# MoBA attention scores: q and k split into high and low float32r parts, three matmul passes per score tile

A Trainium2 kernel in Tile, reviewed for correctness before it was run.

## The reference

~~~python
import math
import jax, jax.numpy as jnp
from jax import lax
import numpy as np
D_MODEL = 1024
BATCH = 1
SEQ = 512
DEPTH = 1
GLA_HEADS = 4
GLA_DK = 256
GLA_DV = 512
GLA_HK = GLA_DK // GLA_HEADS
GLA_HV = GLA_DV // GLA_HEADS
GLA_LOWRANK = 16
GLA_TAU = 16.0
GLA_CHUNK = 64
MOBA_HEADS = 8
MOBA_HD = 64
MOBA_W = MOBA_HEADS * MOBA_HD
MOBA_BLOCK = 256
MOBA_TOPK = 3
MOBA_QCHUNK = 64
SC_W = 512
CONV_W = 3
N_BRANCH = 3
D_FF = 2816
EPS = 1e-6
IN_SPLITS = (GLA_DK, GLA_DK, GLA_DV, GLA_DV, GLA_LOWRANK,
             MOBA_W, MOBA_W, MOBA_W,
             SC_W, SC_W, SC_W,
             N_BRANCH * D_MODEL)
IN_COLS = sum(IN_SPLITS)
kernel_name = "hybrid_gla_moba_shortconv_convffn"
def rmsnorm(x, g):
    xf = x.astype(jnp.float32)
    y = xf * lax.rsqrt(jnp.mean(xf * xf, axis=-1, keepdims=True) + EPS)
    return (y * g.astype(jnp.float32)).astype(x.dtype)
def split_cols(z, sizes):
    out, start = [], 0
    for s in sizes:
        out.append(z[..., start:start + s])
        start += s
    return out
def alibi_slopes(n_heads):
    return 2.0 ** (-8.0 * (jnp.arange(n_heads, dtype=jnp.float32) + 1.0) / n_heads)
def causal_dwconv(x, w):
    c = x.shape[-1]
    return lax.conv_general_dilated(
        x, w[:, None, :].astype(x.dtype), window_strides=(1,), padding=[(CONV_W - 1, 0)],
        dimension_numbers=('NWC', 'WIO', 'NWC'), feature_group_count=c)
def gla_mixer(q, k, v, r, lr, w_lr2, b_lr, g_norm):
    bsz, t_len, _ = q.shape
    nc = t_len // GLA_CHUNK
    f32 = jnp.float32
    log_a = jax.nn.log_sigmoid((lr @ w_lr2 + b_lr).astype(f32)) / GLA_TAU
    def heads(t, hd):
        return t.astype(f32).reshape(bsz, nc, GLA_CHUNK, GLA_HEADS, hd).transpose(1, 0, 3, 2, 4)
    qc = heads(q, GLA_HK) * (GLA_HK ** -0.5)
    kc = heads(k, GLA_HK)
    vc = heads(v, GLA_HV)
    ac = heads(log_a, GLA_HK)
    causal = jnp.tril(jnp.ones((GLA_CHUNK, GLA_CHUNK), dtype=bool))
    def step(state, inp):
        qb, kb, vb, ab = inp
        bcum = jnp.cumsum(ab, axis=-2)
        diff = bcum[..., :, None, :] - bcum[..., None, :, :]
        decay = jnp.exp(jnp.where(causal[:, :, None], diff, -jnp.inf))
        att = jnp.einsum('bhid,bhjd,bhijd->bhij', qb, kb, decay)
        o = att @ vb + jnp.einsum('bhid,bhde->bhie', qb * jnp.exp(bcum), state)
        blast = bcum[..., -1:, :]
        state = (jnp.exp(blast[..., 0, :])[..., None] * state
                 + jnp.einsum('bhjd,bhje->bhde', kb * jnp.exp(blast - bcum), vb))
        return state, o
    s0 = jnp.zeros((bsz, GLA_HEADS, GLA_HK, GLA_HV), f32)
    _, o = lax.scan(step, s0, (qc, kc, vc, ac))
    o = o.transpose(1, 0, 3, 2, 4).reshape(bsz, t_len, GLA_HEADS, GLA_HV)
    o = rmsnorm(o, g_norm).reshape(bsz, t_len, GLA_DV) * jax.nn.silu(r.astype(f32))
    return o.astype(q.dtype)
def moba_mixer(q, k, v):
    bsz, t_len, _ = q.shape
    f32 = jnp.float32
    nb = -(-t_len // MOBA_BLOCK)
    tp = nb * MOBA_BLOCK
    nq = t_len // MOBA_QCHUNK
    ksel = min(MOBA_TOPK, nb)
    def heads(t):
        return t.astype(f32).reshape(bsz, t_len, MOBA_HEADS, MOBA_HD).transpose(0, 2, 1, 3)
    qh = heads(q) * (MOBA_HD ** -0.5)
    pad = ((0, 0), (0, 0), (0, tp - t_len), (0, 0))
    kp = jnp.pad(heads(k), pad)
    vp = jnp.pad(heads(v), pad)
    kblk = kp.reshape(bsz, MOBA_HEADS, nb, MOBA_BLOCK, MOBA_HD)
    vblk = vp.reshape(bsz, MOBA_HEADS, nb, MOBA_BLOCK, MOBA_HD)
    kmean = jnp.mean(kblk, axis=3)
    slopes = alibi_slopes(MOBA_HEADS)[None, :, None, None]
    bi = jnp.arange(bsz)[:, None, None, None]
    hi = jnp.arange(MOBA_HEADS)[None, :, None, None]
    offs = jnp.arange(MOBA_BLOCK)
    def one_chunk(c):
        t0 = c * MOBA_QCHUNK
        qc = lax.dynamic_slice_in_dim(qh, t0, MOBA_QCHUNK, axis=2)
        tpos = t0 + jnp.arange(MOBA_QCHUNK)
        n_own = t0 // MOBA_BLOCK
        gate = jnp.einsum('bhqd,bhnd->bhqn', qc, kmean)
        gate = jnp.where(jnp.arange(nb) < n_own, gate, -jnp.inf)
        _, sel = lax.top_k(gate, ksel)
        sel_valid = sel < n_own
        kg = kblk[bi, hi, sel]
        vg = vblk[bi, hi, sel]
        s_sel = jnp.einsum('bhqd,bhqksd->bhqks', qc, kg)
        spos = sel[..., None] * MOBA_BLOCK + offs
        s_sel = s_sel - slopes[..., None] * (tpos[:, None, None] - spos).astype(f32)
        s_sel = jnp.where(sel_valid[..., None], s_sel, -jnp.inf)
        s_sel = s_sel.reshape(bsz, MOBA_HEADS, MOBA_QCHUNK, ksel * MOBA_BLOCK)
        k_own = lax.dynamic_slice_in_dim(kp, n_own * MOBA_BLOCK, MOBA_BLOCK, axis=2)
        v_own = lax.dynamic_slice_in_dim(vp, n_own * MOBA_BLOCK, MOBA_BLOCK, axis=2)
        dist = (tpos[:, None] - (n_own * MOBA_BLOCK + offs)[None, :])
        s_own = jnp.einsum('bhqd,bhsd->bhqs', qc, k_own)
        s_own = jnp.where(dist >= 0, s_own - slopes * dist.astype(f32), -jnp.inf)
        p = jax.nn.softmax(jnp.concatenate([s_sel, s_own], axis=-1), axis=-1)
        p_sel = p[..., :ksel * MOBA_BLOCK].reshape(bsz, MOBA_HEADS, MOBA_QCHUNK, ksel, MOBA_BLOCK)
        p_own = p[..., ksel * MOBA_BLOCK:]
        return (jnp.einsum('bhqks,bhqksd->bhqd', p_sel, vg)
                + jnp.einsum('bhqs,bhsd->bhqd', p_own, v_own))
    o = lax.map(one_chunk, jnp.arange(nq))
    o = o.transpose(1, 2, 0, 3, 4).reshape(bsz, MOBA_HEADS, t_len, MOBA_HD)
    return o.transpose(0, 2, 1, 3).reshape(bsz, t_len, MOBA_W).astype(q.dtype)
def setup_inputs(seed: int = 0) -> dict:
    key = jax.random.key(seed)
    ks = jax.random.split(key, 20)
    L = DEPTH
    nrm = jax.random.normal
    def gain(k_):
        return 1.0 + 0.01 * nrm(k_, (L, D_MODEL), jnp.float32)
    return {
        "x": nrm(ks[0], (BATCH, SEQ, D_MODEL), jnp.float32),
        "g_mix_pre": gain(ks[1]),
        "w_in": nrm(ks[2], (L, D_MODEL, IN_COLS), jnp.float32) * D_MODEL ** -0.5,
        "gla_w_lr2": nrm(ks[3], (L, GLA_LOWRANK, GLA_DK), jnp.float32) * GLA_LOWRANK ** -0.5,
        "gla_b_lr": 0.1 * nrm(ks[4], (L, GLA_DK), jnp.float32),
        "gla_norm": 1.0 + 0.01 * nrm(ks[5], (L, GLA_HV), jnp.float32),
        "sc_conv_w": nrm(ks[6], (L, CONV_W, SC_W), jnp.float32) * CONV_W ** -0.5,
        "w_br_gla": nrm(ks[7], (L, GLA_DV, D_MODEL), jnp.float32) * GLA_DV ** -0.5,
        "w_br_moba": nrm(ks[8], (L, MOBA_W, D_MODEL), jnp.float32) * MOBA_W ** -0.5,
        "w_br_sc": nrm(ks[9], (L, SC_W, D_MODEL), jnp.float32) * SC_W ** -0.5,
        "w_out": nrm(ks[10], (L, D_MODEL, D_MODEL), jnp.float32) * D_MODEL ** -0.5,
        "g_mix_post": gain(ks[11]),
        "g_ffn_pre": gain(ks[12]),
        "ffn_w_up": nrm(ks[13], (L, D_MODEL, 2 * D_FF), jnp.float32) * D_MODEL ** -0.5,
        "ffn_conv_w": nrm(ks[14], (L, CONV_W, 2 * D_FF), jnp.float32) * CONV_W ** -0.5,
        "ffn_conv_b": 0.01 * nrm(ks[15], (L, 2 * D_FF), jnp.float32),
        "ffn_w_down": nrm(ks[16], (L, D_FF, D_MODEL), jnp.float32) * D_FF ** -0.5,
        "g_ffn_post": gain(ks[17]),
    }
def reference(x, g_mix_pre, w_in, gla_w_lr2, gla_b_lr, gla_norm, sc_conv_w, w_br_gla, w_br_moba,
              w_br_sc, w_out, g_mix_post, g_ffn_pre, ffn_w_up, ffn_conv_w, ffn_conv_b, ffn_w_down,
              g_ffn_post):
    bsz, t_len, _ = x.shape
    for l in range(DEPTH):
        h = rmsnorm(x, g_mix_pre[l])
        (gq, gk, gv, gr, glr, mq, mk, mv, sb, sc, sx, glog) = split_cols(h @ w_in[l], IN_SPLITS)
        br_a = gla_mixer(gq, gk, gv, gr, glr, gla_w_lr2[l], gla_b_lr[l], gla_norm[l])
        br_b = moba_mixer(mq, mk, mv)
        br_c = sb * causal_dwconv(sc * sx, sc_conv_w[l])
        gates = jax.nn.sigmoid(glog.astype(jnp.float32)).reshape(bsz, t_len, N_BRANCH, D_MODEL)
        merged = (gates[..., 0, :] * (br_a @ w_br_gla[l])
                  + gates[..., 1, :] * (br_b @ w_br_moba[l])
                  + gates[..., 2, :] * (br_c @ w_br_sc[l])).astype(x.dtype)
        x = x + rmsnorm(merged @ w_out[l], g_mix_post[l])
        h = rmsnorm(x, g_ffn_pre[l])
        u = causal_dwconv(h @ ffn_w_up[l], ffn_conv_w[l]) + ffn_conv_b[l]
        u_gate, u_up = u[..., :D_FF], u[..., D_FF:]
        y = (jax.nn.silu(u_gate) * u_up) @ ffn_w_down[l]
        x = x + rmsnorm(y, g_ffn_post[l])
    return x
_first_inputs = setup_inputs
def setup_inputs(seed=0):
    import zlib
    import numpy as np
    out = dict(_first_inputs(seed))
    spreads = {}
    factors = {'g_mix_pre': 3.433,
     'gla_b_lr': 3.178,
     'gla_norm': 8.0,
     'g_mix_post': 6.889,
     'g_ffn_pre': 6.942,
     'ffn_conv_b': 6.78,
     'g_ffn_post': 8.0}
    for name, (base, spread) in spreads.items():
        noise = np.random.default_rng([zlib.crc32(name.encode()), seed]).standard_normal(out[name].shape)
        drawn = base * np.exp(spread * noise) if base else spread * noise
        out[name] = __import__('jax').numpy.asarray(drawn.astype(out[name].dtype))
    for name, factor in factors.items():
        out[name] = (out[name] * factor).astype(out[name].dtype)
    return out
_narrow_inputs = setup_inputs
def setup_inputs(seed=0):
    out = dict(_narrow_inputs(seed))
    wider = {'gla_norm': 10.04,
     'g_mix_post': 5.13,
     'g_ffn_pre': 6.06,
     'ffn_conv_b': 5.94,
     'g_ffn_post': 8.54}
    for name, times in wider.items():
        mean = out[name].mean()
        out[name] = (mean + times * (out[name] - mean)).astype(out[name].dtype)
    return out
_drawn_inputs = setup_inputs
def setup_inputs(seed=0):
    import zlib
    import numpy as np
    out = dict(_drawn_inputs(seed))
    spreads = {}
    factors = {}
    for name, (base, spread) in spreads.items():
        noise = np.random.default_rng([zlib.crc32(name.encode()), seed]).standard_normal(out[name].shape)
        drawn = base * np.exp(spread * noise) if base else spread * noise
        out[name] = __import__('jax').numpy.asarray(drawn.astype(out[name].dtype))
    for name, factor in factors.items():
        out[name] = (out[name] * factor).astype(out[name].dtype)
    return out
~~~

## The kernel before

This version passed the check below.

~~~python
from contextlib import ExitStack, nullcontext
from itertools import islice
import concourse.bass as bass
import concourse.tile as tile
from concourse import mybir
from concourse._compat import with_exitstack
F32 = mybir.dt.float32
F32R = mybir.dt.float32r
U32 = mybir.dt.uint32
AF = mybir.ActivationFunctionType
OP = mybir.AluOpType
AX = mybir.AxisListType
P = 128
T = 512
NT = 4
D = 1024
KD = 8
FF = 2816
KF = 22
EPS = 1e-6
C_GQ, C_GK, C_GV, C_GR, C_LR = 0, 256, 512, 1024, 1536
C_MQ, C_MK, C_MV = 1552, 2064, 2576
C_SB, C_SC, C_SX, C_GT = 3088, 3600, 4112, 4624
_TC = {"schedule_with_timeline_sim": True}
NOSYNC = mybir.DependencyInfo(mybir.DependencyClass.NoSync, mybir.DependencyReason.DATA)
@with_exitstack
def hybrid_layer(ctx: ExitStack, tc: tile.TileContext, x, g_mix_pre, w_in, gla_w_lr2, gla_b_lr,
                 gla_norm, sc_conv_w, w_br_gla, w_br_moba, w_br_sc, w_out, g_mix_post, g_ffn_pre,
                 ffn_w_up, ffn_conv_w, ffn_conv_b, ffn_w_down, g_ffn_post, out):
    nc = tc.nc
    x, out = x[0], out[0]
    w_in, w_lr2, w_out = w_in[0], gla_w_lr2[0], w_out[0]
    w_up, w_down = ffn_w_up[0], ffn_w_down[0]
    def pool(name, bufs=1, **kw):
        return tc.alloc_tile_pool(name=name, bufs=bufs, **kw)
    cp = pool("const")
    sp = pool("small", bufs=8)
    wp = pool("weights")
    rw = pool("raw_weights", bufs=2, side="right")
    ctx.enter_context(tc.manual_schedule(engines={nc.tensor.engine}))
    pp = pool("psum", bufs=4, space=bass.MemoryType.PSUM)
    cnt = [0]
    def nm(s):
        cnt[0] += 1
        return f"{s}_{cnt[0]}"
    def psum(tag="side"):
        return pp.tile([P, 512], F32, tag=tag, name=nm("ps"), bufs=3 if tag == "main" else 5)
    flip = [0]
    def psum_any():
        flip[0] += 1
        return psum("main" if flip[0] % 8 in (1, 3, 5) else "side")
    def after(ins, earlier, why):
        tc.add_manual_dep(ins.ins, earlier.ins.name, NOSYNC, reason=why)
    def load_w(src, shape):
        raw = rw.tile([P, 2176], F32, tag="raw", name=nm("raw"))
        n = 1
        for s in shape:
            n *= s
        v = raw[:, :n].rearrange("p (a b) -> p a b", a=shape[0])
        nc.sync.dma_start(v, src)
        return v
    def split_w(src, a, b, home=None):
        with tc.high_priority():
            if home is None:
                home = [wp.tile([P, 1088], F32R, tag=tag, name=nm(tag), bufs=5) for tag in ("whi", "wlo")]
            hv, lv = [z[:, :a * b].rearrange("p (a b) -> p a b", a=a) for z in home]
            ins = nc.scalar.activation(hv, src, AF.Copy)
            if first_splits:
                after(ins, first_splits.pop(), "the start's own copies come first")
            nc.vector.tensor_tensor(lv, src, hv.bitcast(F32), op=OP.subtract)
        return hv, lv
    first_splits = []
    def mm3(ps, terms, start=True, stop=True):
        first = last = None
        n = len(terms)
        for i, (lh, ll, rh, rl) in enumerate(terms):
            for j, (l, r) in enumerate(((lh, rh), (lh, rl), (ll, rh))):
                last = nc.tensor.matmul(ps, l, r, start=start and i == 0 and j == 0,
                                        stop=stop and i == n - 1 and j == 2)
                first = first or last
        return first, last
    def mm3c(ps, terms):
        n = len(terms)
        for i in range(0, n, 4):
            mm3(ps, terms[i:i + 4], start=i == 0, stop=i + 4 >= n)
            yield
    class Stream:
        def __init__(self, gen):
            self.gen, self.marks, self.over = gen, set(), False
        def step(self):
            try:
                m = next(self.gen)
                if m is not None:
                    self.marks.add(m)
                    self.step()
            except StopIteration:
                self.over = True
        def beside(self, side):
            for n in side:
                if isinstance(n, str):
                    while n not in self.marks:
                        assert not self.over, n
                        self.step()
                else:
                    for _ in range(n):
                        self.step()
        def finish(self):
            while not self.over:
                self.step()
    def bcast_row(g):
        return bass.AP(tensor=g.tensor, offset=g.offset, ap=[[0, P], [1, D]])
    def rstd(ss, n, inv):
        ms = sp.tile([P, n], F32, tag="ms", name=nm("ms"))
        nc.vector.tensor_scalar(ms, ss, inv, EPS, OP.mult, OP.add)
        r = sp.tile([P, n], F32, tag="rs", name=nm("rs"))
        nc.gpsimd.tensor_tensor(r, ms, mhalf[:, :n], op=OP.pow)
        return r
    ident = cp.tile([P, P], F32, name="ident")
    nc.gpsimd.iota(ident, pattern=[[1, P]], base=0, channel_multiplier=-1,
                   allow_small_or_imprecise_dtypes=True)
    nc.vector.tensor_scalar(ident, ident, 0.0, None, op0=OP.is_equal)
    mhalf = cp.tile([P, 4], F32, name="mhalf")
    nc.vector.memset(mhalf, -0.5)
    hp = pool("hT")
    hh = hp.tile([P, KD, T], F32R, name="hh")
    hl = hp.tile([P, KD, T], F32R, name="hl")
    last_hi = [None]
    st = pool("start", bufs=2, side="right")
    def squares(xt, pl):
        ss = sp.tile([P, 1], F32, tag="ss", name=nm("ss"))
        h = pl.tile([P, D], F32, tag="h", name=nm("h"))
        nc.scalar.activation(h, xt, AF.Square, accum_out=ss)
        return ss, h
    def normed(xt, g, pl):
        ss, h = squares(xt, pl)
        r = rstd(ss, 1, 1.0 / D)
        nc.vector.scalar_tensor_tensor(h, xt, r, g, op0=OP.mult, op1=OP.mult)
        return h
    def transposed_scaled(h, t, between=(None, None)):
        for b in range(2):
            ps = psum()
            for i in range(4):
                k = 4 * b + i
                nc.tensor.transpose(ps[:, i * P:(i + 1) * P], h[:, k * P:(k + 1) * P], ident)
            ts_ = slice(t * P, (t + 1) * P)
            for i in range(4):
                k = 4 * b + i
                last_hi[0] = nc.scalar.activation(hh[:, k, ts_], ps[:, i * P:(i + 1) * P], AF.Copy,
                                                  scale=gcol[:, k:k + 1])
            if between[b]:
                between[b]()
            for i in range(4):
                k = 4 * b + i
                nc.vector.scalar_tensor_tensor(hl[:, k, ts_], ps[:, i * P:(i + 1) * P], gcol[:, k:k + 1],
                                               hh[:, k, ts_].bitcast(F32), op0=OP.mult, op1=OP.subtract)
    def transposed_split(h, th, tl, t, ps_):
        for b in range(2):
            ps = ps_()
            for i in range(4):
                k = 4 * b + i
                nc.tensor.transpose(ps[:, i * P:(i + 1) * P], h[:, k * P:(k + 1) * P], ident)
            pv = ps.rearrange("p (k t) -> p k t", k=4)
            hv = th[:, 4 * b:4 * b + 4, t * P:(t + 1) * P]
            lv = tl[:, 4 * b:4 * b + 4, t * P:(t + 1) * P]
            nc.scalar.activation(hv, pv, AF.Copy)
            nc.vector.tensor_tensor(lv, pv, hv.bitcast(F32), OP.subtract)
    def load_v(u):
        raw = rw.tile([P, 2176], F32, tag="raw", name=nm("vraw"))
        n = 272 if u else 256
        rv = raw[:, :8 * n].rearrange("p (k c) -> p k c", k=KD)
        c = C_GV + 256 * (1 - u)
        if u:
            nc.scalar.dma_start(rv[:, :, 256:], w_in[:, C_LR:C_LR + 16].rearrange("(k p) c -> p k c", p=P))
        for k in (0, 4):
            nc.sync.dma_start(rv[:, k:k + 4, :256],
                              w_in[k * P:(k + 4) * P, c:c + 256].rearrange("(k p) c -> p k c", p=P))
        return rv
    grow = st.tile([KD, P], F32, name="grow", bufs=1)
    nc.scalar.dma_start(grow, g_mix_pre.rearrange("a (k c) -> (a k) c", c=P))
    gcol = st.tile([P, KD], F32, name="gcol", bufs=1)
    xts = [st.tile([P, D], F32, tag="x", name=f"x{t}", bufs=4) for t in range(NT)]
    warm = st.tile([P, 512], mybir.dt.bfloat16, name="warm", bufs=1)
    nc.vector.memset(warm, 0.0)
    wps = psum()
    def warm_up(n):
        for _ in range(n):
            nc.tensor.matmul(wps, warm[:, :P], warm, start=True, stop=True)
    warm_up(6)
    gps = psum()
    nc.tensor.transpose(gps[:, :KD], grow, ident[:KD, :KD])
    warm_up(7)
    def load_x(t):
        nc.sync.dma_start(xts[t], x[t * P:(t + 1) * P])
    load_x(0)
    vraw = [load_v(0)]
    load_x(1)
    vraw.append(load_v(1))
    load_x(2)
    load_x(3)
    b8 = pool("b8")
    gc = pool("mixer_const")
    def big(name):
        return b8.tile([P, 4, T], F32, tag="b8", name=name, bufs=9)
    def bigr(name):
        return b8.tile([P, 4, T], F32R, tag="b8", name=name, bufs=9)
    v = big("v")
    lrt = gc.tile([P, NT, 32], F32, name="lrt")
    nc.gpsimd.memset(lrt, 0.0)
    nc.gpsimd.memset(lrt[:, :, 16:17], 1.0)
    wv = {}
    def hi_v(u, half):
        n = 272 if u else 256
        hi, lo = [wp.tile([P, 1088], F32R, tag=tag, name=nm(tag), bufs=5)[:, :4 * n].rearrange(
            "p (a b) -> p a b", a=4) for tag in ("whi", "wlo")]
        nc.scalar.activation(hi, vraw[u][:, 4 * half:4 * half + 4], AF.Copy)
        wv[u, half] = hi, lo
    def lo_v(u, half):
        hi, lo = wv[u, half]
        nc.vector.tensor_tensor(lo, vraw[u][:, 4 * half:4 * half + 4], hi.bitcast(F32), OP.subtract)
    def v_mm(ps, t, u, before_lo=None):
        n = 272 if u else 256
        ts_ = slice(t * P, (t + 1) * P)
        for j, (l, part) in enumerate(((hh, 0), (hl, 0), (hh, 1))):
            if j == 2 and before_lo:
                before_lo()
            for k in range(KD):
                nc.tensor.matmul(ps[:, :n], l[:, k, ts_], wv[u, k // 4][part][:, k % 4],
                                 start=j == 0 and k == 0, stop=j == 2 and k == KD - 1)
    def v_out(ps, t, u):
        nc.scalar.activation(v[:, t, (1 - u) * 256:(2 - u) * 256], ps[:, :256], AF.Copy)
        if u:
            nc.vector.tensor_copy(lrt[:, t, :16], ps[:, 256:272])
    with tc.manual_schedule(engines={nc.scalar.engine, nc.vector.engine}):
        nc.vector.tensor_copy(gcol, gps[:, :KD])
        def start_norm(t):
            ss, h = squares(xts[t], st)
            r = rstd(ss, 1, 1.0 / D)
            nc.vector.tensor_scalar(h, xts[t], r, None, op0=OP.mult)
            return h
        hn = start_norm(0)
        hi_v(0, 0)
        lo_v(0, 0)
        transposed_scaled(hn, 0, (lambda: hi_v(0, 1), lambda: lo_v(0, 1)))
        for t in range(NT):
            pa, pb = psum("main"), psum("main")
            v_mm(pa, t, 0)
            if t < 3:
                hn = start_norm(t + 1)
            if t == 0:
                for half in range(2):
                    hi_v(1, half)
                    lo_v(1, half)
            v_out(pa, t, 0)
            v_mm(pb, t, 1, (lambda: transposed_scaled(hn, t + 1)) if t < 3 else None)
            v_out(pb, t, 1)
            if t == 2:
                first_splits.append(last_hi[0])
    st.release()
    tp = pool("setup", side="right")
    upper = gc.tile([P, P], F32, name="upper")
    nc.gpsimd.memset(upper, 1.0 / 16.0)
    nc.gpsimd.affine_select(upper, upper, pattern=[[1, P]], compare_op=OP.is_ge, fill=0.0,
                            base=0, channel_multiplier=-1)
    masks = {}
    jj = tp.tile([P, 64], mybir.dt.int32, name="jj")
    ii = tp.tile([P, 64], mybir.dt.int32, name="ii")
    nc.gpsimd.iota(jj, pattern=[[0, 64]], base=0, channel_multiplier=1)
    nc.gpsimd.iota(ii, pattern=[[1, 64]], base=0, channel_multiplier=0)
    nc.vector.tensor_scalar(jj, jj, 63, None, op0=OP.bitwise_and)
    xo = tp.tile([P, 64], mybir.dt.int32, name="xo")
    nc.vector.tensor_tensor(xo, jj, ii, OP.bitwise_xor)
    gt = tp.tile([P, 64], mybir.dt.int32, name="gt")
    nc.vector.tensor_tensor(gt, ii, jj, OP.is_gt)
    for s in (32, 16, 8, 4, 2, 1):
        m = gc.tile([P, 64], mybir.dt.int32, name=f"mask{s}")
        ge = tp.tile([P, 64], mybir.dt.int32, name=f"ge{s}", tag="ge")
        nc.vector.tensor_scalar(ge, xo, s, None, op0=OP.is_ge)
        nc.vector.tensor_scalar(m, xo, 2 * s, None, op0=OP.is_lt)
        nc.vector.tensor_tensor(m, m, ge, OP.mult)
        nc.vector.tensor_tensor(m, m, gt, OP.mult)
        masks[s] = m
    mask32 = gc.tile([P, 64], F32, name="mask32f")
    nc.vector.tensor_copy(mask32, masks[32])
    masks[0] = gc.tile([P, 64], mybir.dt.int32, name="mask0")
    nc.vector.tensor_tensor(masks[0], ii, jj, OP.is_equal)
    wlr = gc.tile([P, 256], F32, name="wlr")
    nc.gpsimd.memset(wlr, 0.0)
    for t in range(NT):
        nc.sync.dma_start(wlr[32 * t:32 * t + 16], w_lr2)
        nc.sync.dma_start(wlr[32 * t + 16:32 * t + 17], gla_b_lr)
    rows = tp.tile([64, 5, P], F32, name="rows")
    nc.gpsimd.memset(rows, 0.0)
    nc.sync.dma_start(rows[0:44, 0:3], ffn_conv_w[0].rearrange("i (j c) -> j i c", c=P))
    nc.sync.dma_start(rows[0:44, 3], ffn_conv_b[0].rearrange("(j c) -> j c", c=P))
    nc.sync.dma_start(rows[0:12, 4], sc_conv_w[0].rearrange("i (j c) -> (i j) c", c=P))
    nc.sync.dma_start(rows[12:13, 4], gla_norm)
    cw = cp.tile([P, 5, 64], F32, name="cw")
    ps = psum()
    for i in range(5):
        nc.tensor.transpose(ps[:, i * 64:(i + 1) * 64], rows[:, i], ident[0:64, 0:64])
    nc.vector.tensor_copy(cw, ps[:, :320].rearrange("p (a b) -> p a b", a=5))
    gnorm = cw[:, 4, 12:13]
    tp.release()
    def cols_cm(src, kk, c0, n, rh, rl, evac):
        for u in range(n // 256):
            c = c0 + 256 * u
            raw = load_w(src[:, c:c + 256].rearrange("(k p) c -> p k c", p=P), (kk, 256))
            for e in range(2):
                hi, lo = split_w(raw[:, :, e * P:(e + 1) * P], kk, P)
                ps = psum("main")
                yield from mm3c(ps, [(hi[:, k], lo[:, k], rh[:, k], rl[:, k]) for k in range(kk)])
                evac(ps, 2 * u + e)
    def cols_tm(c0, n, dst):
        for u in range(n // 256):
            c = c0 + 256 * u
            raw = load_w(w_in[:, c:c + 256].rearrange("(k p) c -> p k c", p=P), (KD, 256))
            wa = split_w(raw[:, 0:4], 4, 256)
            wb = split_w(raw[:, 4:8], 4, 256)
            for t in range(NT):
                ts_ = slice(t * P, (t + 1) * P)
                ps = psum("main")
                terms = []
                for k in range(KD):
                    hi, lo = wa if k < 4 else wb
                    terms.append((hh[:, k, ts_], hl[:, k, ts_], hi[:, k % 4], lo[:, k % 4]))
                mm3(ps[:, :256], terms)
                nc.vector.tensor_copy(dst[:, t, u * 256:(u + 1) * 256], ps[:, :256])
                yield
    rs_ = big("silu_r")
    qk = big("gla_qk")
    def columns():
        yield from cols_cm(w_in, KD, C_GR, 512, hh, hl, lambda ps, c: nc.scalar.activation(rs_[:, c], ps, AF.Silu))
        yield "r"
        yield from cols_cm(w_in, KD, C_GQ, 256, hh, hl,
                           lambda ps, c: nc.scalar.activation(qk[:, c], ps, AF.Copy, scale=0.125))
        yield from cols_cm(w_in, KD, C_GK, 256, hh, hl, lambda ps, c: nc.vector.tensor_copy(qk[:, 2 + c], ps))
        yield "gla"
        yield from cols_cm(w_in, KD, C_MQ, 512, hh, hl,
                           lambda ps, c: nc.scalar.activation(mq[:, c], ps, AF.Copy, scale=0.125))
        yield from cols_cm(w_in, KD, C_MK, 512, hh, hl, lambda ps, c: nc.vector.tensor_copy(mk[:, c], ps))
        yield from cols_tm(C_MV, 512, mv)
        yield "moba"
        yield from cols_cm(w_in, KD, C_SC, 512, hh, hl, lambda ps, c: nc.vector.tensor_copy(sc[:, c], ps))
        yield from cols_cm(w_in, KD, C_SX, 512, hh, hl, evac_x)
        yield from cols_cm(w_in, KD, C_SB, 512, hh, hl, evac_b)
        yield from gates(0)
    first_sig = [None]
    gate = {}
    def gates(dp):
        gate[dp] = gs = [big(nm("gate")) for _ in range(2)]
        for b in range(3):
            def evac_g(ps, e, b=b):
                ins = nc.scalar.activation(gs[e][:, b], ps, AF.Sigmoid)
                if first_sig[0] is None:
                    first_sig[0] = ins
                    after(ins, last_exp[0], "one change of table")
            yield from cols_cm(w_in, KD, C_GT + b * D + dp * 256, 256, hh, hl, evac_g)
    def evac_x(ps, c):
        p = cx.tile([P, T], F32, tag="p", name=nm("scp"), bufs=2)
        nc.vector.tensor_tensor(p, ps, sc[:, c], OP.mult)
        nc.scalar.activation(sc[:, c], p, AF.Copy, scale=cw[:, 4, 8 + c:9 + c])
        nc.vector.scalar_tensor_tensor(sc[:, c, 1:], p[:, :T - 1], cw[:, 4, 4 + c:5 + c], sc[:, c, 1:],
                                       op0=OP.mult, op1=OP.add)
        nc.vector.scalar_tensor_tensor(sc[:, c, 2:], p[:, :T - 2], cw[:, 4, c:c + 1], sc[:, c, 2:],
                                       op0=OP.mult, op1=OP.add)
    def evac_b(ps, c):
        p = cx.tile([P, T], F32, tag="p", name=nm("scb"), bufs=2)
        nc.vector.tensor_tensor(p, ps, sc[:, c], OP.mult)
        nc.scalar.activation(brC[0][:, c], p, AF.Copy)
        nc.vector.tensor_tensor(brC[1][:, c], p, brC[0][:, c].bitcast(F32), OP.subtract)
    main = Stream(columns())
    while "r" not in main.marks:
        main.step()
    gp = pool("gla", side="right")
    nc.scalar.preload_act_table_set("natural_log_exp_and_others")
    Ls = []
    def gla_decay():
        lrT = gp.tile([P, P], F32, tag="KA", name="lrT", bufs=2)
        ps = psum()
        nc.tensor.transpose(ps[:, :P], lrt.rearrange("p a b -> p (a b)"), ident)
        nc.vector.tensor_copy(lrT, ps[:, :P])
        yield 2
        la = []
        banks = [psum() for _ in range(NT)]
        for t in range(NT):
            rs = slice(32 * t, 32 * t + 32)
            nc.tensor.matmul(banks[t][:, :256], lrT[rs], wlr[rs], start=True, stop=True, tile_position=(32 * t, 0))
        for half in range(2):
            az = gp.tile([P, 512], F32, tag="E", name=nm("az"), bufs=4)
            for i in range(2):
                nc.scalar.activation(az[:, i * 256:(i + 1) * 256], banks[2 * half + i][:, :256], AF.Abs)
            nc.scalar.activation(az, az, AF.Exp, scale=-1.0)
            nc.scalar.activation(az, az, AF.Ln, bias=1.0)
            l = gp.tile([P, 512], F32, tag="QA", name=nm("la"), bufs=2)
            for i in range(2):
                c = slice(i * 256, (i + 1) * 256)
                nc.vector.scalar_tensor_tensor(l[:, c], banks[2 * half + i][:, :256], 0.0, az[:, c],
                                               op0=OP.min, op1=OP.subtract)
            la.append(l)
        yield 4
        for ct in range(2):
            ps = psum()
            for t in range(NT):
                c = (t % 2) * 256 + ct * P
                nc.tensor.matmul(ps[:, t * P:(t + 1) * P], la[t // 2][:, c:c + P], upper, start=True, stop=True)
            L = gp.tile([P, NT, P], F32, tag="L", name=nm("L"), bufs=2)
            nc.vector.tensor_copy(L.rearrange("p a b -> p (a b)"), ps)
            Ls.append(L)
    mq, mk, mv = big("mq"), big("mk"), big("mv")
    main.beside(gla_decay())
    brA = (bigr("brA_hi"), bigr("brA_lo"))
    sc = big("sc")
    Ws = []
    def gla_across(ct):
        q, k = qk[:, ct], qk[:, 2 + ct]
        L = Ls[ct]
        L2 = L.rearrange("p a b -> p (a b)")
        q3, k3 = q.rearrange("p (a b) -> p a b", a=NT), k.rearrange("p (a b) -> p a b", a=NT)
        e1 = gp.tile([P, NT, P], F32, tag="E", name=nm("E"), bufs=4)
        nc.scalar.activation(e1, L, AF.Exp)
        qa = gp.tile([P, NT, P], F32, tag="QA", name=nm("QA"), bufs=2)
        nc.gpsimd.tensor_tensor(qa[:, 0:2], q3[:, 1:3], e1[:, 1:3], op=OP.mult)
        nc.gpsimd.tensor_tensor(qa[:, 3], q3[:, 3], e1[:, 3], op=OP.mult)
        nc.vector.tensor_scalar(qa[:, 2], qa[:, 3], e1[:, 2, P - 1:P], None, op0=OP.mult)
        e2 = gp.tile([P, NT, P], F32, tag="E", name=nm("E"), bufs=4)
        nc.vector.tensor_tensor(e2[:, 0:3], L[:, 0:3, P - 1:P].to_broadcast([P, 3, P]), L[:, 0:3], OP.subtract)
        nc.scalar.activation(e2[:, 0:3], e2[:, 0:3], AF.Exp)
        ka = gp.tile([P, NT, P], F32, tag="KA", name=nm("KA"), bufs=2)
        nc.gpsimd.tensor_tensor(ka[:, 0:3], k3[:, 0:3], e2[:, 0:3], op=OP.mult)
        nc.vector.tensor_scalar(ka[:, 3], ka[:, 0], e1[:, 1, P - 1:P], None, op0=OP.mult)
        return qa, ka
    def gla_pair(ct, across):
        q, k = qk[:, ct], qk[:, 2 + ct]
        L2 = Ls[ct].rearrange("p a b -> p (a b)")
        qa, ka = across
        ac = [gp.tile([P, 768], F32, tag="ac", name=nm("ac"), bufs=2) for _ in range(2)]
        banks = [[psum() for _ in range(2)] for _ in range(2)]
        for b, c, kt, qt in ((0, slice(0, 128), 0, 0), (0, slice(128, 384), 3, slice(1, 3)),
                             (1, slice(0, 256), 1, slice(1, 3)), (1, slice(256, 384), 2, 3)):
            for h in range(2):
                hs = slice(64 * h, 64 * h + 64)
                nc.tensor.matmul(banks[b][h][:, c], ka[hs, kt], qa[hs, qt], start=True, stop=True)
        for b in range(2):
            for h in range(2):
                nc.scalar.activation(ac[h][:, 384 * b:384 * b + 384], banks[b][h][:, 0:384], AF.Copy)
        yield 2 - ct
        at, ad = [], []
        for h in range(2):
            at.append(gp.tile([P, NT, P], F32, tag="at", name=nm("at"), bufs=2))
            ad.append(gp.tile([P, NT, 64], F32, tag="ad", name=nm("ad"), bufs=2))
            nc.gpsimd.memset(at[h][64:128, :, 0:64], 0.0)
        def masked(m):
            return m[:, None, :].to_broadcast([P, NT, 64])
        def decayed(s):
            if not s:
                return k, q
            nb = T // (2 * s)
            Lv = L2.rearrange("p (n w) -> p n w", w=2 * s)
            e = gp.tile([P, T], F32, tag="E", name=nm("E"), bufs=4)
            ev = e.rearrange("p (n w) -> p n w", w=2 * s)
            nc.vector.tensor_tensor(ev, Lv, Lv[:, :, s - 1:s].to_broadcast([P, nb, 2 * s]), OP.subtract)
            nc.scalar.activation(e, e, AF.Abs)
            nc.scalar.activation(e, e, AF.Exp, scale=-1.0)
            kv = k.rearrange("p (n w) -> p n w", w=2 * s)
            qv = q.rearrange("p (n w) -> p n w", w=2 * s)
            nc.gpsimd.tensor_tensor(ev[:, :, 0:s], ev[:, :, 0:s], kv[:, :, 0:s], op=OP.mult)
            nc.vector.tensor_tensor(ev[:, :, s:], ev[:, :, s:], qv[:, :, s:], OP.mult)
            return e, e
        for group in ((64, 32), (16, 8), (4, 2), (1, 0)):
            ops = [decayed(s) for s in group]
            banks = [[psum()[:, :256].rearrange("p (a b) -> p a b", a=NT) for _ in range(2)] for _ in group]
            for s, (kl, qr), bank in zip(group, ops, banks):
                for t in range(NT):
                    lo, hi = slice(t * P, t * P + 64), slice(t * P + 64, t * P + P)
                    for h in range(2):
                        hs = slice(64 * h, 64 * h + 64)
                        pv = bank[h]
                        if s == 64:
                            nc.tensor.matmul(pv[0:64, t], kl[hs, lo], qr[hs, hi], start=True, stop=True)
                        else:
                            nc.tensor.matmul(pv[0:64, t], kl[hs, lo], qr[hs, lo], start=True, stop=True)
                            nc.tensor.matmul(pv[64:128, t], kl[hs, hi], qr[hs, hi], start=True, stop=True)
            for s, bank in zip(group, banks):
                for h in range(2):
                    pv = bank[h]
                    if s == 64:
                        nc.scalar.activation(at[h][0:64, :, 64:128], pv[0:64], AF.Copy)
                    elif s == 32:
                        nc.vector.tensor_tensor(ad[h], pv, masked(mask32), OP.mult)
                    else:
                        with tc.high_priority() if group[1] == 0 else nullcontext():
                            nc.vector.copy_predicated(ad[h], masked(masks[s]), pv)
            if group[1] == 0:
                with tc.high_priority():
                    for h in range(2):
                        for b in (0, 64):
                            nc.scalar.activation(at[h][b:b + 64, :, b:b + 64], ad[h][b:b + 64], AF.Copy)
            yield 2
        for i in range(NT):
            po = psum()
            for h in range(2):
                hd = 2 * ct + h
                c, cv = slice(h * P, (h + 1) * P), slice(hd * P, (hd + 1) * P)
                for j in range(i + 1):
                    if j == i:
                        l = at[h][:, i]
                    elif j == 0:
                        l = ac[h][:, (i - 1) * P:i * P]
                    elif j == 1:
                        l = ac[h][:, 384 + (i - 2) * P:384 + (i - 1) * P]
                    else:
                        l = ac[h][:, 640:768]
                    nc.tensor.matmul(po[:, c], l, v[:, j, cv], start=j == 0, stop=j == i)
            o = gp.tile([P, 2, P], F32, tag="o", name=nm("o"), bufs=4)
            pv = po[:, :256].rearrange("p (a b) -> p a b", a=2)
            nc.scalar.activation(o, pv, AF.Square)
            ss = sp.tile([P, 2], F32, tag="ss2", name=nm("ss2"))
            nc.vector.tensor_reduce(ss, o, axis=AX.X, op=OP.add)
            r = rstd(ss, 2, 1.0 / P)
            nc.vector.tensor_tensor(o, pv, r.unsqueeze(2).to_broadcast([P, 2, P]), OP.mult)
            outs[ct].append(o)
            if i % 2:
                yield 1
    outs = ([], [])
    def gla_gated(ct):
        for h in range(2):
            hd = 2 * ct + h
            ps = psum()
            for i in range(NT):
                nc.tensor.transpose(ps[:, i * P:(i + 1) * P], outs[ct][i][:, h], ident)
            b = rs_[:, hd]
            nc.vector.scalar_tensor_tensor(b, ps, gnorm, b, op0=OP.mult, op1=OP.mult)
            nc.scalar.activation(brA[0][:, hd], b, AF.Copy)
            nc.vector.tensor_tensor(brA[1][:, hd], b, brA[0][:, hd].bitcast(F32), OP.subtract)
        yield 1
    main.beside(iter(["gla"]))
    across = [gla_across(ct) for ct in range(2)]
    main.beside(gla_pair(0, across[0]))
    second = gla_pair(1, across[1])
    main.beside(islice(second, 2))
    main.beside(gla_gated(0))
    main.beside(second)
    main.beside(iter([1]))
    main.beside(gla_gated(1))
    gp.release()
    gc.release()
    main.beside(iter(["moba"]))
    cx = pool("sc", side="right")
    mp = pool("moba", side="right")
    base = mp.tile([P, T], F32, name="base")
    nc.gpsimd.iota(base, pattern=[[1, T]], base=-384, channel_multiplier=-1,
                   allow_small_or_imprecise_dtypes=True)
    nc.gpsimd.affine_select(base, base, pattern=[[-1, T]], compare_op=OP.is_ge, fill=-1e37,
                            base=384, channel_multiplier=1)
    brB = (bigr("brB_hi"), bigr("brB_lo"))
    brC = (bigr("brC_hi"), bigr("brC_lo"))
    last_exp = [None]
    def scores(pair, then):
        bias, pr = [], [{}, {}]
        for e in range(2):
            bias.append(mp.tile([P, T], F32, tag="bias", name=nm("bias"), bufs=2))
            nc.gpsimd.tensor_scalar(bias[e], base, 2.0 ** -(2 * pair + e + 1), None, op0=OP.mult)
        for group, more in zip(((3, 2), (1, 0)), then):
            out_ = {}
            for i in group:
                for e in range(2):
                    out_[i, e] = psum() if i else out_[1, e][:, 256:384]
            for i in group:
                n = (i + 1) * P
                for e in range(2):
                    hs = slice(64 * e, 64 * e + 64)
                    nc.tensor.matmul(out_[i, e][:, :n], mq[hs, pair, i * P:(i + 1) * P], mk[hs, pair, :n],
                                     start=True, stop=True)
            more = more()
            for i in group:
                n = (i + 1) * P
                for e in range(2):
                    ps = out_[i, e][:, :n]
                    s = mp.tile([P, n], F32, tag=f"p{i}", name=nm("p"), bufs=4)
                    mx = sp.tile([P, 1], F32, tag="mx", name=nm("mx"))
                    nc.vector.tensor_tensor_reduce(out=s, in0=bias[e][:, T - n:], in1=ps, scale=-1.0,
                                                   scalar=3e38, op0=OP.add, op1=OP.min, accum_out=mx)
                    sm = sp.tile([P, 1], F32, tag="sm", name=nm("sm"))
                    last_exp[0] = nc.scalar.activation(s, s, AF.Exp, bias=mx, scale=-1.0, accum_out=sm)
                    rc = sp.tile([P, 1], F32, tag="rc", name=nm("rc"))
                    nc.vector.reciprocal(rc, sm)
                    nc.vector.tensor_scalar(s, s, rc, None, op0=OP.mult)
                    pr[e][i] = s
            if more:
                more()
            yield 2
        ready.append(pr)
    def transposed(pr):
        banks = [psum() for _ in range(3)]
        pts = [mp.tile([P, n], F32, tag=f"pt{j}", name=nm("pt"), bufs=2) for j, n in enumerate((512, 384, 384))]
        for j in range(NT):
            ps = banks[j] if j < 3 else banks[2][:, 256:384]
            for i in range(j, NT):
                nc.tensor.transpose(ps[:, (i - j) * P:(i - j + 1) * P], pr[i][:, j * P:(j + 1) * P], ident)
        def copies():
            for j, n in enumerate((512, 384, 384)):
                if j % 2:
                    nc.vector.tensor_copy(pts[j], banks[j][:, :n])
                else:
                    nc.scalar.activation(pts[j], banks[j][:, :n], AF.Copy)
        return (pts[0], pts[1], pts[2][:, :256], pts[2][:, 256:384]), copies
    def mixed(pair, pts):
        po = psum()
        for j in range(NT):
            for e in range(2):
                hd = 2 * pair + e
                nc.tensor.matmul(po[64 * e:64 * e + 64, j * P:], mv[:, j, hd * 64:(hd + 1) * 64], pts[e][j],
                                 start=j == 0, stop=j == NT - 1)
        nc.scalar.activation(brB[0][:, pair], po, AF.Copy)
        nc.vector.tensor_tensor(brB[1][:, pair], po, brB[0][:, pair].bitcast(F32), OP.subtract)
    ready = []
    def moba():
        def nothing():
            return None
        yield from scores(0, (nothing, nothing))
        for pair in range(4):
            pts = []
            def turn(e):
                pt, copies = transposed(ready[pair][e])
                pts.append(pt)
                return copies
            if pair == 0:
                yield from scores(1, (nothing, lambda: turn(0)))
            elif pair < 3:
                yield from scores(pair + 1, (lambda: mixed(pair - 1, last), lambda: turn(0)))
            else:
                mixed(pair - 1, last)
                yield 1
                turn(0)()
                yield 1
            turn(1)()
            yield 2
            last = pts
        mixed(3, last)
        yield 1
    main.beside(moba())
    main.finish()
    mp.release()
    cx.release()
    mg = pool("merged", side="right")
    mh = mg.tile([P, KD, T], F32R, name="mh")
    ml = mg.tile([P, KD, T], F32R, name="ml")
    for dp in range(4):
        if dp:
            Stream(gates(dp)).finish()
        gs = gate[dp]
        wb = []
        for b, w in enumerate((w_br_gla, w_br_moba, w_br_sc)):
            raw = load_w(w[0][:, dp * 256:(dp + 1) * 256].rearrange("(k p) c -> p k c", p=P), (4, 256))
            wb.append(split_w(raw, 4, 256))
        for e in range(2):
            d = 2 * dp + e
            acc = None
            for b, br in enumerate((brA, brB, brC)):
                ps = psum()
                hi, lo = wb[b]
                es = slice(e * P, (e + 1) * P)
                mm3(ps, [(hi[:, k, es], lo[:, k, es], br[0][:, k], br[1][:, k]) for k in range(4)])
                g = gs[e][:, b]
                nc.vector.tensor_tensor(g, ps, g, OP.mult)
                if acc is not None:
                    nc.gpsimd.tensor_tensor(g, g, acc, op=OP.add)
                acc = g
            nc.scalar.activation(mh[:, d], acc, AF.Copy)
            nc.vector.tensor_tensor(ml[:, d], acc, mh[:, d].bitcast(F32), OP.subtract)
    b8.release()
    hp.release()
    x1p = pool("x1")
    x1 = x1p.tile([P, NT, D], F32, name="x1")
    ah = pool("act_split", bufs=5)
    h2p = pool("h2")
    h2h = h2p.tile([P, KD, T], F32R, name="h2h")
    h2l = h2p.tile([P, KD, T], F32R, name="h2l")
    kp = pool("kept", bufs=2, side="right")
    ep = pool("epi", bufs=3, side="right")
    g2 = ep.tile([P, D], F32, name="g2", bufs=1)
    nc.sync.dma_start(g2, bcast_row(g_mix_post))
    g3 = ep.tile([P, D], F32, name="g3", bufs=1)
    nc.sync.dma_start(g3, bcast_row(g_ffn_pre))
    for t in range(NT):
        nc.sync.dma_start(x1[:, t], x[t * P:(t + 1) * P])
    def row_major(w, kk, resident, getl, epilogue, middle=None, keep=None):
        flip[0] = 0
        accs = [[psum_any() for _ in range(2)] for _ in range(NT)]
        wts = []
        for k in range(0, kk, 2):
            raw = load_w(w[k * P:(k + 2) * P].rearrange("(k p) c -> p k c", p=P), (2, D))
            for e in range(2):
                kt = k + e
                if keep and kt >= kk - resident:
                    wts.append(keep(kt, raw[:, e:e + 1]))
                else:
                    hl_ = split_w(raw[:, e:e + 1], 1, D)
                    wts.append([[z[:, 0, n * 512:(n + 1) * 512] for n in range(2)] for z in hl_])
                if kt < kk - resident:
                    lh, ll = getl(kt)
                    for t in range(NT):
                        ts_ = slice(t * P, (t + 1) * P)
                        for n in range(2):
                            mm3(accs[t][n], [(lh[:, ts_], ll[:, ts_], wts[kt][0][n], wts[kt][1][n])],
                                start=kt == 0, stop=False)
        if middle:
            middle()
        ls = {kt: getl(kt) for kt in range(kk - resident, kk)}
        last = None
        for t in range(NT):
            ts_ = slice(t * P, (t + 1) * P)
            for n in range(2):
                if n and t and middle:
                    epilogue(t - 1, accs, True)
                last = mm3(accs[t][n], [(ls[kt][0][:, ts_], ls[kt][1][:, ts_], wts[kt][0][n], wts[kt][1][n])
                                        for kt in range(kk - resident, kk)], start=False)[1]
            epilogue(t, accs)
    def post_norm(pl, acc, g, res, dst):
        ss = sp.tile([P, 2], F32, tag="ss2", name=nm("ss2"))
        y = pl.tile([P, D], F32, tag="h", name=nm("y"))
        ns = [slice(n * 512, (n + 1) * 512) for n in range(2)]
        def square(n):
            junk = pl.tile([P, 512], F32, tag="sq", name=nm("sq"), bufs=1) if dst is res else dst[:, ns[n]]
            nc.scalar.activation(junk, acc[n], AF.Square, accum_out=ss[:, n:n + 1])
        square(0)
        nc.vector.tensor_scalar(ss[:, 0:1], ss[:, 0:1], D * EPS, None, op0=OP.add)
        nc.vector.tensor_tensor(y[:, ns[0]], acc[0], g[:, ns[0]], OP.mult)
        square(1)
        ms = sp.tile([P, 1], F32, tag="ms", name=nm("ms"))
        nc.vector.tensor_scalar(ms, ss[:, 1:2], ss[:, 0:1], 1.0 / D, OP.add, OP.mult)
        r = sp.tile([P, 1], F32, tag="rs", name=nm("rs"))
        nc.gpsimd.tensor_tensor(r, ms, mhalf[:, :1], op=OP.pow)
        nc.vector.tensor_tensor(y[:, ns[1]], acc[1], g[:, ns[1]], OP.mult)
        for n in range(2):
            nc.vector.scalar_tensor_tensor(dst[:, ns[n]], y[:, ns[n]], r, res[:, ns[n]], op0=OP.mult, op1=OP.add)
    first = []
    hs2 = []
    def epi1(t, accs, late=False):
        if late:
            if t:
                transposed_split(hs2[t - 1], h2h, h2l, t - 1, psum_any)
            return
        xt = x1[:, t]
        post_norm(ep, accs[t], g2, xt, xt)
        hs2.append(normed(x1[:, t], g3, ep))
        if t == 3:
            for i, (_, _, w) in enumerate(ws):
                if i % 2:
                    transposed_split(hs2[2 + i // 2], h2h, h2l, 2 + i // 2, psum_any)
                ps = psum_any()
                up_mm(ps, w, slice(0, 256))
                first.append(ps)
    def up_unit(jp, part):
        raw = load_w(w_up[:, part * FF + jp * 256:part * FF + (jp + 1) * 256].rearrange("(k p) c -> p k c", p=P),
                     (KD, 256))
        return [split_w(raw[:, :, e * P:(e + 1) * P], KD, P) for e in range(2)]
    def up_mm(ps, w, tok):
        hi, lo = w
        return mm3(ps[:, tok], [(hi[:, k], lo[:, k], h2h[:, k, tok], h2l[:, k, tok]) for k in range(KD)])
    ws = []
    def first_up():
        ws.extend((part, e, w) for part in range(2) for e, w in enumerate(up_unit(0, part)))
    def keep_out(kt, src):
        if kt >= 6:
            home = [kp.tile([P, D], F32R, tag=tag, name=nm(tag)) for tag in ("khi", "klo")]
            return [[z[:, 0, n * 512:(n + 1) * 512] for n in range(2)] for z in split_w(src, 1, D, home)]
        halves = []
        for n in range(2):
            home = [ah.tile([P, T], F32R, tag=tag, name=nm(tag)) for tag in ("ahi", "alo")]
            halves.append([z[:, 0] for z in split_w(src[:, :, n * 512:(n + 1) * 512], 1, 512, home)])
        return [[halves[n][z] for n in range(2)] for z in range(2)]
    row_major(w_out, KD, 4, lambda k: (mh[:, k], ml[:, k]), epi1, first_up, keep_out)
    ep.release()
    kp.release()
    mg.release()
    ap = pool("act", side="right")
    a = ap.tile([P, KF, T], F32, name="a")
    fp = pool("ffn", side="right")
    dn = pool("down", bufs=2, side="right")
    g4 = dn.tile([P, D], F32, name="g4", bufs=1)
    nc.sync.dma_start(g4, bcast_row(g_ffn_post))
    last_up = None
    def up_evac(ps, jp, part, e, ups):
        j = part * KF + 2 * jp + e
        u = fp.tile([P, T], F32, tag=f"u{part}", name=nm("u"), bufs=3)
        if part == 0:
            nc.scalar.activation(u, ps, AF.Copy, scale=cw[:, 2, j:j + 1])
        else:
            nc.scalar.activation(u, ps, AF.Identity, scale=cw[:, 2, j:j + 1], bias=cw[:, 3, j:j + 1])
        nc.vector.scalar_tensor_tensor(u[:, 1:], ps[:, :T - 1], cw[:, 1, j:j + 1], u[:, 1:], op0=OP.mult, op1=OP.add)
        nc.vector.scalar_tensor_tensor(u[:, 2:], ps[:, :T - 2], cw[:, 0, j:j + 1], u[:, 2:], op0=OP.mult, op1=OP.add)
        if part == 0:
            nc.scalar.activation(u, u, AF.Silu, bias=cw[:, 3, j:j + 1])
            ups[e] = u
        else:
            nc.vector.tensor_tensor(a[:, 2 * jp + e], ups[e], u, OP.mult)
    for jp in range(KF // 2):
        ups = {}
        if jp == 0:
            for ps, (part, e, w) in zip(first, ws):
                up_mm(ps, w, slice(256, 512))
                up_evac(ps, jp, part, e, ups)
            continue
        for part in range(2):
            for e, w in enumerate(up_unit(jp, part)):
                ps = psum_any()
                last_up = up_mm(ps, w, slice(0, 512))[1]
                up_evac(ps, jp, part, e, ups)
    h2p.release()
    def get_a(k):
        hi = ah.tile([P, T], F32R, tag="ahi", name=nm("ahi"))
        lo = ah.tile([P, T], F32R, tag="alo", name=nm("alo"))
        nc.scalar.activation(hi, a[:, k], AF.Copy)
        nc.vector.tensor_tensor(lo, a[:, k], hi.bitcast(F32), OP.subtract)
        return hi, lo
    def epi2(t, accs):
        o = dn.tile([P, D], F32, tag="o", name=nm("o"))
        post_norm(dn, accs[t], g4, x1[:, t], o)
        for n in range(2):
            nc.sync.dma_start(out[t * P:(t + 1) * P, n * 512:(n + 1) * 512], o[:, n * 512:(n + 1) * 512])
    row_major(w_down, KF, 4, get_a, epi2)
    for p_ in (dn, fp, ap, ah, x1p, rw, wp, pp, sp, cp):
        p_.release()
_INS = ["x", "g_mix_pre", "w_in", "gla_w_lr2", "gla_b_lr", "gla_norm", "sc_conv_w", "w_br_gla", "w_br_moba",
        "w_br_sc", "w_out", "g_mix_post", "g_ffn_pre", "ffn_w_up", "ffn_conv_w", "ffn_conv_b", "ffn_w_down",
        "g_ffn_post"]
def kernel(**inputs):
    import numpy as _np
    import concourse.bacc as _bacc
    import concourse.tile as _tile
    from concourse import mybir as _mybir
    from concourse.bass_utils import run_bass_kernel_spmd as _run
    nc = _bacc.Bacc("TRN2", target_bir_lowering=False, num_devices=1)
    arrays, args = {}, []
    for name in _INS:
        a = _np.ascontiguousarray(inputs[name])
        arrays[f"in_{name}_dram"] = a
        args.append(nc.dram_tensor(f"in_{name}_dram", a.shape, _mybir.dt.from_np(a.dtype), kind="ExternalInput").ap())
    args.append(nc.dram_tensor("out_0_dram", (1, T, D), _mybir.dt.from_np(_np.dtype("float32")), kind="ExternalOutput").ap())
    with _tile.TileContext(nc, **_TC) as tc:
        hybrid_layer(tc, *args)
    r = _run(nc, [arrays], core_ids=[0])
    return r.results[0]["out_0_dram"]
~~~

## The change

The change replaces the plain fp32 score matmul of the MoBA branch with the three-pass float32r scheme that other matmuls of the layer, such as those of `mm3`, already use. For each head pair, the pair's slices of `mq` and `mk` are split once into high and low parts and kept in one four-plane tile, `qs`. The products high·high, high·low and low·high then accumulate in the same PSUM bank as before. The tile comes from the existing `b8` pool, so no SBUF is added.

~~~diff
--- before.py
+++ after.py
@@ -559,19 +559,24 @@
         bias, pr = [], [{}, {}]
         for e in range(2):
             bias.append(mp.tile([P, T], F32, tag="bias", name=nm("bias"), bufs=2))
             nc.gpsimd.tensor_scalar(bias[e], base, 2.0 ** -(2 * pair + e + 1), None, op0=OP.mult)
+        qs = bigr("qk_split")
+        for src, c in ((mq, 0), (mk, 2)):
+            nc.scalar.activation(qs[:, c], src[:, pair], AF.Copy)
+            nc.vector.tensor_tensor(qs[:, c + 1], src[:, pair], qs[:, c].bitcast(F32), OP.subtract)
         for group, more in zip(((3, 2), (1, 0)), then):
             out_ = {}
             for i in group:
                 for e in range(2):
                     out_[i, e] = psum() if i else out_[1, e][:, 256:384]
             for i in group:
                 n = (i + 1) * P
-                for e in range(2):
-                    hs = slice(64 * e, 64 * e + 64)
-                    nc.tensor.matmul(out_[i, e][:, :n], mq[hs, pair, i * P:(i + 1) * P], mk[hs, pair, :n],
-                                     start=True, stop=True)
+                for j, (a, b) in enumerate(((0, 2), (0, 3), (1, 2))):
+                    for e in range(2):
+                        hs = slice(64 * e, 64 * e + 64)
+                        nc.tensor.matmul(out_[i, e][:, :n], qs[hs, a, i * P:(i + 1) * P], qs[hs, b, :n],
+                                         start=j == 0, stop=j == 2)
             more = more()
             for i in group:
                 n = (i + 1) * P
                 for e in range(2):
~~~

## The check

The check is the build for the chip, then a run in the instruction-level simulator with its race detector on. The run must end, and the outputs must be finite and agree with the reference within bounds. The ways it can end:

A. it passes
B. a data race: two accesses to the same memory (SBUF, PSUM or DRAM) that nothing orders, a PSUM bank conflict among them
C. a semaphore race: a wait that different increments can meet, or an increment or clear that is not ordered with a wait and can change what the wait sees
D. deadlock or hang: instructions wait on each other for ever, whether the build finds the cycle, the simulator stops, or the run times out
E. NaN or inf turns up in an output or on the way
F. wrong values: finite, but they differ from the reference by more than the check allows
G. a read of memory that was never written or still holds another tile's data, or an access out of bounds
H. the build refuses the kernel: no space, an operand or instruction that the hardware rules do not allow, or a check of the builder such as low-precision accumulation
I. the chip stops the program with an error

## The review, before the run

**Riskiest place: slots of tag `b8`.** The tag has `bufs=9`, and `qs = bigr("qk_split")` now asks for a slot in each of the four `scores` calls. A slot is taken at first write, in code order within the tag, so the position of each first write has to be counted.

Count the plain yields of `columns()`. Each `cols_cm` chunk yields twice, and its `evac` runs on the next resume. GR is 1–8, GQ 9–12, GK 13–16, MQ 17–24, MK 25–32, MV 33–40, SC 41–48, SX 49–56 and SB 57–64.

- The loop to mark `"r"` ends at 9, and `gla_decay` (2+4) ends at 15. Mark `"gla"` ends at 17.
- `gla_pair(0)` (2+8+2) ends at 29, and the two items of `islice(second, 2)` (1+2) end at 32. `gla_gated(0)` ends at 33.
- The rest of `second` (6+2) ends at 41, `iter([1])` at 42 and `gla_gated(1)` at 43.
- In `moba()`, `scores(0)` ends at 47. `scores(1)` plus its turn ends at 53.
- `scores(2)` ends at 57, and the `yield 2` after its turn takes 58 and 59. Resuming towards 59 runs `evac_b(ps, 0)`.

So `brC_hi` and `brC_lo` are first written before `scores(3)` begins. The tag order is v, silu_r, gla_qk, mq, mk, brA_hi, brA_lo, mv, sc, qs0, qs1, qs2, brB_hi, brB_lo, brC_hi, brC_lo, qs3.

Slots when `brC_lo` is due:
- v, silu_r, gla_qk, qs0, qs1 and qs2 can all be free by then.
- mq and mk are still needed by the pair 3 split, `nc.scalar.activation(qs[:, c], src[:, pair], AF.Copy)`.
- mv is needed up to `mixed(3)`, and sc up to `evac_b(3)`. The two brA and two brB tiles live until the merge.
- That makes 8, and `brC_hi` is the ninth. `brC_lo` finds no slot.

What could release one?
- mq and mk need the qs3 split, which stands behind `brC_lo` in the tag and has no slot of its own.
- sc needs SB chunk 3 (yields 63–64). The tensor engine is under `manual_schedule`, and `scores(3)`, which reads qs3, comes earlier in its order.
- mv needs `mixed(3)`, later still.

Every release waits on qs3, and qs3 waits on a release. The cycle is closed.

The old code had the same pressure at `brC_lo` but survived. There `scores(3)` read mq and mk directly on the tensor engine and needed no new `b8` tile. Its matmuls could run, mq was released, and `brC_lo` took that slot. VectorE is not in manual order at this point, so the waiting subtract did not hold up the softmax.

**Checked and found safe**
- PSUM accumulation: `start=j == 0, stop=j == 2`, with the two heads in different banks. Block i=0 shares the bank of i=1, but its `start` comes after the i=1 group has finished. The Trainium skill's PSUM page says a first matmul clears flags and not data, so the finished columns survive.
- Operands: both come from the same 64 partitions (`hs`), the output has 128 rows, and n ≤ 512.
- Indices: planes 0/1 are q high/low and 2/3 are k high/low. The pairs (0,2), (0,3), (1,2) are the intended products.
- Uninitialised reads: all four planes of `qs` are written over 128×512 before use.
- Ordering: Tile tracks ScalarE, then VectorE, then TensorE through `qs`, so no race is evident.
- Numerics: only low·low is dropped, as in `mm3`. mq already carries the 0.125 scale.
- Space: the nine 8 KiB slots are unchanged.
- Names: `a`, `b`, `c` and `src` are local to `scores`.

A small doubt remains over float32r matmuls with 64 contraction rows and 128 columns, a form not used elsewhere here.

The least trustworthy place is the `qs` allocation for pair 3, behind `brC_lo`.

Chances: A 6%, B 1%, C 1%, D 86%, E 1%, F 1%, G 1%, H 3%, I 0%.

Forecast: D

## The result

The version deadlocked.

~~~text
DeadlockException: Deadlock detected!
Tile whi_522_3058 (needed by I-3060, InstActivation from kernel.py::67) is waiting for a slot of tag 'whi' of pool 'weights' (bufs=5); all of that tag's slots are held by whi_433_2690, whi_461_2793, whi_489_2891, whi_502_2947, whi_512_3007.
Tile brC_lo_2043 (needed by I-2689, InstTensorTensor from kernel.py::370) is waiting for a slot of tag 'b8' of pool 'b8' (bufs=9); all of that tag's slots are held by brA_hi_866, brA_lo_867, brB_hi_2040, brB_lo_2041, brC_hi_2042, mk_730, mq_729, mv_731, sc_868.
Tile raw_536_3198 (needed by I-3199, InstDMACopy from kernel.py::60) is waiting for a slot of tag 'raw' of pool 'raw_weights' (bufs=2); all of that tag's slots are held by raw_521_3056, raw_529_3129.
If the tiles on a line above must be live at the same time, raise bufs= for their tag or give some of them another tag.
  line 846, in kernel: with _tile.TileContext(nc, **_TC) as tc:
~~~

## The repair

A later version passed the same check. Against the failing version:

~~~diff
--- before.py
+++ after.py
@@ -553,6 +553,7 @@
     nc.gpsimd.affine_select(base, base, pattern=[[-1, T]], compare_op=OP.is_ge, fill=-1e37,
                             base=384, channel_multiplier=1)
     brB = (bigr("brB_hi"), bigr("brB_lo"))
+    qs = bigr("qk_split")
     brC = (bigr("brC_hi"), bigr("brC_lo"))
     last_exp = [None]
     def scores(pair, then):
@@ -560,7 +561,6 @@
         for e in range(2):
             bias.append(mp.tile([P, T], F32, tag="bias", name=nm("bias"), bufs=2))
             nc.gpsimd.tensor_scalar(bias[e], base, 2.0 ** -(2 * pair + e + 1), None, op0=OP.mult)
-        qs = bigr("qk_split")
         for src, c in ((mq, 0), (mk, 2)):
             nc.scalar.activation(qs[:, c], src[:, pair], AF.Copy)
             nc.vector.tensor_tensor(qs[:, c + 1], src[:, pair], qs[:, c].bitcast(F32), OP.subtract)
~~~

## Which parts matter

Each of these was run through the same check:

- only the part of the repair at lines 556 to 556 (from `brC = (bigr("brC_hi"), bigr("brC_lo"))`) of the failing version: deadlocked, as before

## Why

**The fault.** The change puts `qs = bigr("qk_split")` inside `scores`, so each of the four pairs asks for its own slot of tag `b8`, which has `bufs=9`. The request for pair 3 comes in code order after the first writes of `brC_hi` and `brC_lo`.

**Where the requests stand.** Counting plain yields of `columns()`, the two SB yields for c=0 are 57 and 58. Resuming towards 59 runs `evac_b(ps, 0)`, which first writes `brC[0]` and then `brC[1]`. The main stream reaches 59 at the `yield 2` of `moba()` that follows `scores(2)` and its turn. `scores(3)` starts after that. Slots of one tag go to tiles in code order, so the order is qs of pair 2, brB_hi, brB_lo, brC_hi, brC_lo, qs of pair 3.

**The waiter and the holders.** In code order the holders come first: mq, mk, mv, sc, the two brA tiles, the two brB tiles and brC_hi. That is nine, exactly the tool's list. The waiter `brC_lo_2043`, needed by an `InstTensorTensor`, comes next. Behind it stands the pair 3 split:

- mq and mk now have one reader left, `nc.scalar.activation(qs[:, c], src[:, pair], AF.Copy)` and its subtract for pair 3. Those need a slot behind `brC_lo`.
- The score matmuls of pair 3 read that split. TensorE is under `manual_schedule`, so everything later on it waits too. That includes `mixed(3)`, which would free mv, and the last SB matmuls, whose `evac_b` would free sc.
- brA, brB and brC_hi live until the merge, later still.

So `brC_lo` waits for a release, and every release waits for a tile queued behind `brC_lo`. The list itself agrees: no `qk_split` tile is held, yet mq and mk are, so their last split has not run.

The `whi` and `raw` lines fit as consequences. With TensorE stopped, split weights are not consumed, so later splits find no `whi` slot and raw tiles are not released.

**The repair.** It makes one `qs` before `brC` and removes the allocation inside `scores`. The tile takes its slot at its first write, in `scores(0)`, and pairs 1 to 3 rewrite it. The pair 3 split then needs no new slot. By count, brA, brB, mq, mk, mv, sc and qs fill the nine slots. `brC_hi` waits, the pair 3 split frees mq and mk, and both brC tiles take those slots. This cures the cycle. It was not raised buffering: `bufs=9` is unchanged.

The inserted line alone deadlocked as before. `scores` still assigned its own local `qs`, so the outer tile was never written and took no slot. The insertion is therefore not enough without the removal. Removing it alone would leave `qs` undefined; not run. The position before `brC` should not matter, since the slot comes at first write; not run.

**The tool's advice.** `raise bufs=` by one should not be enough: `brC_lo` would take the tenth slot and the pair 3 `qs` would still need an eleventh. Not run, and whether SBUF has room for eleven is not shown.

**Not settled.** The single tile makes each pair's split wait for the previous pair's score matmuls. What that costs in time is not shown.

## On a chip

Nothing reaches a chip here, because the build stops at slot allocation. If the same slot order were forced onto the engines they would wait for ever: the Trainium skill's page on debugging hangs names an unsatisfiable set of dependencies as a cause of a hang. That the order has no way out rests on the code and the tool's message.

## The review in hindsight

The review was right, and the tool's list of holders for `b8` is the one it predicted: mq, mk, mv, sc, both brA, both brB and brC_hi, with `brC_lo` waiting.

The deciding step was counting the interleaved yields: "Resuming towards 59 runs `evac_b(ps, 0)`." That placed both brC tiles ahead of the fourth `qs` in the tag's order. It then asked what would release mq, mk, sc and mv, and found every answer behind "qs3"; the brA and brB tiles it had already placed as live until the merge.

Comparing with the old code also mattered. By the same count the old version had the same nine holders ahead of `brC_lo`, but its pair 3 matmuls read mq and mk directly and needed no new slot.

Its small doubt about 64-row float32r matmuls is closed, as far as this check goes, by the later version, which keeps those matmuls and passed. It did not mention that the stall would spread to `whi` and `raw`, but nothing in its argument depended on that.

## What to carry to other kernels

When a change adds a tile to a tag that is already full, list that tag's first writes in code order, counting generator yields where two streams interleave. At each full point ask what releases every holder, and whether that release needs a tile queued later in the same tag. Where only a temporary's use can free a slot, the temporary must not itself stand behind the tile waiting for that slot. One cure is to allocate it once, have it first written early, and rewrite it; then count the slots again, because the kept tile holds its slot longer. After hoisting an allocation, remove the inner one, since a local assignment leaves the hoisted tile unused.
